# A change to a kernel

A Trainium2 kernel in Tile. Each change is traced through the code before it is run; then its result is given, and at the end why.

## The inputs

From the reference program:

~~~python
D_MODEL = 1024
BATCH = 1
SEQ = 2048
DEPTH = 2
DEC_BATCH = 8
DEC_SEQ = 1
PAST_LEN = 2048
PAGE_SIZE = 128
N_A_LAYERS = DEPTH // 2
N_B_LAYERS = DEPTH - N_A_LAYERS
E_A = D_MODEL
GROUP_CH = 16
N_GROUPS = E_A // GROUP_CH
P_STATE = 64
N_HEADS = 16
HEAD_DIM = D_MODEL // N_HEADS
E_B = N_HEADS * HEAD_DIM
Q_BLOCK = 128
SB_BIAS_INIT = -7.0
EPS = 1e-6
kernel_name = 'yoco_s5_stickbreak_decoder_step'
F32 = jnp.float32
~~~

The reference program's inputs, by name, type and shape:

~~~text
x_prompt: float32 [1, 2048, 1024]
x_sample: float32 [8, 1, 1024]
c_prompt: float32 [1, 1024]
c_sample: float32 [8, 1024]
state_ssm_re: float32 [1, 8, 64, 64]
state_ssm_im: float32 [1, 8, 64, 64]
cache_k: float32 [160, 128, 16, 64]
cache_v: float32 [160, 128, 16, 64]
page_table: int32 [8, 16]
g_pre_a: float32 [1, 1024]
g_post_a: float32 [1, 1024]
w_mod_a: float32 [1, 1024, 3072]
b_mod_a: float32 [1, 3072]
w_in_a: float32 [1, 1024, 2048]
lam_re: float32 [1, 64, 64]
lam_im: float32 [1, 64, 64]
log_dt: float32 [1, 64]
bmat_re: float32 [1, 64, 64, 16]
bmat_im: float32 [1, 64, 64, 16]
cmat_re: float32 [1, 64, 16, 64]
cmat_im: float32 [1, 64, 16, 64]
d_skip: float32 [1, 1024]
w_glu: float32 [1, 1024, 1024]
b_glu: float32 [1, 1024]
w_out_a: float32 [1, 1024, 1024]
g_kv: float32 [1024]
w_mod_kv: float32 [1024, 2048]
b_mod_kv: float32 [2048]
w_kv: float32 [1024, 2048]
g_pre_b: float32 [1, 1024]
g_post_b: float32 [1, 1024]
w_mod_b: float32 [1, 1024, 3072]
b_mod_b: float32 [1, 3072]
w_in_b: float32 [1, 1024, 2048]
sb_bias: float32 [1, 16]
w_out_b: float32 [1, 1024, 1024]
~~~

## The kernel

This version passes the check below. Parts that the changes do not touch are left out, as marked.

~~~python
from contextlib import ExitStack
import numpy as np
import concourse.bass as bass
import concourse.tile as tile
from concourse import mybir
FT = mybir.dt.float32
FR = mybir.dt.float32r
BF = mybir.dt.bfloat16
I32 = mybir.dt.int32
AF = mybir.ActivationFunctionType
OP = mybir.AluOpType
PSUM = bass.MemoryType.PSUM
DRAM = bass.MemoryType.DRAM
D = 1024
SEQ = 2048
NS = 8
NG = 64
GC = 16
PS = 64
NH = 16
HD = 64
NPG = 16
KT = 8
NGP = NG // 2
CH = 256
NC1 = SEQ + NS
EPS = 1e-6
# ... lines 28 to 33 stand in the diff
    def __init__(self, tc, ins, outs, scr):
        self.tc, self.nc, self.I, self.O, self.scr = tc, tc.nc, ins, outs, scr
    def mm(self, out, lhsT, rhs, start, stop):
        self.nc.tensor.matmul(out, lhsT, rhs, start=start, stop=stop, skip_group_check=True)
    def tr(self, out, in_):
        n = in_.shape[0]
        b = in_.start_partition()
        self.nc.tensor.transpose(out, in_, self.idf[b:b + n, b:b + n])
    def rsqrt(self, pool, ss, n, m, tag):
        nc = self.nc
        v = pool.tile([128, m], FT, tag=tag + "v", name="rsv")[:n]
        y = pool.tile([128, m], FT, tag=tag + "y", name="rsy")[:n]
        t = pool.tile([128, m], FT, tag=tag + "t", name="rst")[:n]
        nc.vector.tensor_scalar(v, ss, 1.0 / D, EPS, OP.mult, OP.add)
        nc.vector.tensor_scalar(y.bitcast(I32), v.bitcast(I32), -0.5, 1597463007.0, OP.mult, OP.add)
        for _ in range(3):
            nc.vector.scalar_tensor_tensor(t, y, -0.5, y, OP.mult, OP.mult)
            nc.vector.tensor_tensor(t, t, v, OP.mult)
            nc.vector.scalar_tensor_tensor(y, t, 1.5, y, OP.add, OP.mult)
        return y
    def pool(self, ctx, name, bufs=1, side="left"):
        return ctx.enter_context(self.tc.tile_pool(name=name, bufs=bufs, side=side, reuse_waits="tile"))
# ... lines 56 to 62 stand in the diff
                with tc.tile_pool(name="ps", bufs=2, space=PSUM) as self.ps:
                    self.nC = 2
                    self.consts()
                    self.rp = ctx.enter_context(tc.tile_pool(name="rp", bufs=3))
                    self.wr = {"w0": self.pool(ctx, "wr0")}
                    self.phase_a1()
                    self.wr["w1"] = self.pool(ctx, "wr1")
                    self.phase_a2(c)
                with tc.tile_pool(name="ps1", bufs=5, space=PSUM, reuse_waits="tile") as self.ps:
# ... lines 72 to 74 left out
            self.ps = ctx.enter_context(tc.tile_pool(name="ps2", bufs=2, space=PSUM, reuse_waits="tile"))
            self.phase_b2()
    def consts(self):
# ... lines 78 to 89 left out
        nc.vector.tensor_reduce(self.sel4, self.idf.rearrange("p (a b) -> p a b", a=4), axis=mybir.AxisListType.X, op=OP.add)
        self.idb = cp.tile([128, 128], BF, name="idb")
        nc.vector.tensor_copy(self.idb, self.idf)
        self.msk = cp.tile([128, 256], BF, name="msk")
        nc.vector.memset(self.msk, -1e30)
        nc.gpsimd.affine_select(out=self.msk, in_=self.msk, pattern=[[1, 256]], base=0, channel_multiplier=-1,
                                compare_op=OP.is_ge, fill=0.0)
        self.zero = cp.tile([128, 1], FT, name="zero")
        nc.vector.memset(self.zero, 0.0)
        self.one = cp.tile([128, 1], FT, name="one")
        nc.vector.memset(self.one, 1.0)
    def psA(self):
        return self.ps.tile([128, 512], FT, tag="A", name="psA")
    def psB(self):
        return self.ps.tile([128, 2, 512], FT, tag="B", name="psB")
# ... lines 105 to 111 stand in the diff
        o = 0
        self.vo = {}
        for n, k in (("b_mod_a", 24), ("b_mod_kv", 16), ("b_mod_b", 24), ("g_pre_a", 8), ("g_kv", 8),
                     ("g_pre_b", 8), ("b_glu", 8), ("g_post_a", 8), ("g_post_b", 8)):
            nc.gpsimd.dma_start(rows[o:o + k], dram(I[n], 0, [[128, k], [1, 128]]))
            self.vo[n] = o
            o += k
        p = self.psC()
        self.tr(p[:, :112], rows)
        self.vT = self.cp.tile([128, 112], FT, name="vT")
        nc.vector.tensor_copy(self.vT, p[:, :112])
    def silu_c(self, pool):
        nc, I = self.nc, self.I
# ... lines 125 to 130 left out
        nc.vector.scalar_tensor_tensor(sg, sg, 1.0, c, OP.add, OP.mult)
        p = self.psC()
        self.tr(p[:, :72], sg)
        self.cT = self.cp.tile([128, KT, 32], FT, name="cT")
        nc.vector.memset(self.cT, 0.0)
        nc.vector.tensor_copy(self.cT[:, :, 0:9], p[:, :72].rearrange("p (n k) -> p k n", k=KT))
    def mod_wide(self, pool, w, c0, width, kparts):
        nc = self.nc
        ncols = w.shape[-1]
        p = self.psA()[:, :width]
        step = KT // kparts
        for q in range(kparts):
            wt = pool.tile([128, step, width], FT, tag="mw", name="mw", bufs=4)
            nc.sync.dma_start(wt, dram(w, q * step * 128 * ncols + c0, [[ncols, 128], [128 * ncols, step], [1, width]]))
            for s in range(step):
                k = q * step + s
                g = k % 4
                self.mm(p[32 * g:32 * g + 32, :], self.cT[:, k, :], wt[:, s, :], k < 4, k >= 4)
        m = pool.tile([128, width], FT, tag="msb", name="msb")
        nc.scalar.activation(m, p, AF.Copy)
        nf = width // 128
        p = self.psC()
        for f in range(nf):
            self.mm(p[:, f * 9:(f + 1) * 9], m[:, f * 128:(f + 1) * 128], self.sel[:, 0:9], True, True)
        return p[:, :9 * nf].rearrange("p (f n) -> p f n", n=9)
    def mod_finish(self, p, dst, f0, nf, b_mod, g, one):
        nc = self.nc
        d = dst[:, f0:f0 + nf, :]
# ... lines 159 to 165 left out
    def mods_later(self, pool, todo):
        nc = self.nc
        jobs = [(j, f) for j in todo for f in range(KT)]
        def load(j, f):
            w, c0 = j[0], j[1]
# ... lines 171 to 177 left out
        def finish(m, j, f):
            p = self.psC()[:, :9]
            self.mm(p, m, self.sel[:, 0:9], True, True)
            w, c0, dst, b, g, one, gd = j
# ... lines 182 to 186 left out
                r = self.rp.tile([128, 512], FT, tag="wraw", name="mrow")[:9]
# ... lines 188 to 190 left out
        late = None
        for i, (j, f) in enumerate(jobs):
# ... lines 193 to 203 left out
            late = (m, j, f)
# ... lines 205 to 207 left out
    def s5_params(self, pool, pool2):
        nc, I, cp = self.nc, self.I, self.cp
        V = nc.vector
# ... lines 211 to 274 left out
        for cc in (-1 / 5040, 1 / 120, -1 / 6):
# ... lines 276 to 278 left out
        for cc in (1 / 40320, -1 / 720, 1 / 24, -0.5):
# ... lines 280 to 294 left out
        W = t((128, 2, NGP))
# ... lines 296 to 401 left out
    def kpad_zero(self, pool):
        nc = self.nc
        zz = pool.tile([128, 112], FT, name="zz")
# ... lines 405 to 407 left out
    def s5_prep(self, gp):
        nc, sp = self.nc, self.sp
        V, G = nc.vector, nc.gpsimd
# ... lines 411 to 415 left out
        B = P[:, 18:50].rearrange("p (r c) -> p r c", r=2)
# ... lines 417 to 426 left out
        x1, x2 = tile_([128, 2, 16, 16], "A", 2), tile_([128, 2, 16, 16], "B", 2)
# ... lines 428 to 442 left out
    def s5_mats(self, gp, P, EP, tab, F9):
        nc, sp = self.nc, self.sp
        V, G = nc.vector, nc.gpsimd
# ... lines 446 to 454 left out
        kt = tile_([64, 128], "kt")
# ... lines 456 to 465 left out
    def s5_first(self, gp, P, wE, T, tab, F9):
        nc, sp = self.nc, self.sp
        V, G = nc.vector, nc.gpsimd
# ... lines 469 to 472 left out
        us = dram(self.uS, gp * 2 * 128, [[8, 16], [128, 2], [1, 8]])
# ... lines 474 to 506 left out
    def s5_second(self, gp, T, U, F9, S):
        nc, sp = self.nc, self.sp
# ... lines 509 to 518 left out
    def s5_states(self, pool):
        nc, O = self.nc, self.O
# ... lines 521 to 554 left out
            raw = self.rp.tile([128, 4, width], FT, tag="wraw", name="wraw")
# ... lines 556 to 567 left out
    def x_block(self, xp, xr, cb):
        nc, I = self.nc, self.I
        xt = []
        ss = xp.tile([128, 4], FT, tag="ss", name="ss", bufs=2)
        for i in range(4):
# ... lines 573 to 575 left out
            jk = xp.tile([128, D], BF, tag="h", name="jk", bufs=2)
            nc.scalar.activation(jk, x, AF.Square, accum_out=ss[:, i:i + 1])
            xt.append(x)
        rs = self.rsqrt(xp, ss, 128, 4, "rs")
# ... lines 580 to 599 left out
    def phase_a1(self):
        nc, tc, I, cp = self.nc, self.tc, self.I, self.cp
        self.W = {}
# ... lines 603 to 606 left out
        self.x1 = self.scr("x1", [NC1, D])
        self.gD = self.scr("gD", [2, 9, D])
        with ExitStack() as c1:
# ... lines 610 to 617 left out
            W = lambda slot: self.split_w(wp, I["w_in_a"], 2 * D, slot * 128, 128)
# ... lines 619 to 663 left out
        for c0, n in (((0, 512),) if cb < 3 else ((0, 256), (256, 264))):
# ... lines 665 to 680 left out
    def linears(self, wp, ep, w):
        I = self.I
        W = lambda slot: self.split_w(wp, I["w_in_a"], 2 * D, slot * 128, 128)
        for half in range(2):
# ... lines 685 to 697 left out
        for _ in units:
            pass
    def s5_units(self):
        a = self.s5_mats(*self.s5_prep(0))
        prev = None
        for gp in range(NGP):
# ... lines 704 to 708 left out
            prev = cur
# ... lines 710 to 714 left out
        I, o = self.I, self.vo
# ... lines 716 to 718 left out
        for half in range(2):
# ... lines 720 to 728 left out
        for _ in mods:
            pass
    def sample_cols(self, pool, xs, sc, sh, hhi, hlo, cols, extra=None):
        nc = self.nc
        ss = pool.tile([8, 1], FT, tag="sss", name="sss")
        nc.scalar.activation(self.rp.tile([128, D], BF, tag="wraw", name="jk")[:8], xs, AF.Square, accum_out=ss)
        rs = self.rsqrt(pool, ss, 8, 1, "rss")
        nc.vector.tensor_scalar(xs, xs, rs, None, OP.mult)
        p = self.psC()
        for k in range(KT):
            self.tr(p[:, k * 8:(k + 1) * 8], xs[:, k * 128:(k + 1) * 128])
        pv = p[:, :64].rearrange("p (k s) -> p k s", s=8)
        for s_, b_, hi, lo in ([(sc, sh, hhi, hlo)] + ([extra] if extra else [])):
            t = pool.tile([128, KT, 8], FT, tag="sct", name="sct")
            nc.vector.tensor_mul(t, pv, s_[:, :, 1:9])
            nc.vector.tensor_add(t, t, b_[:, :, 1:9])
            nc.vector.tensor_copy(hi[:, :, cols], t)
            nc.vector.tensor_sub(lo[:, :, cols], t, hi[:, :, cols].bitcast(FT))
    def slots(self, slot):
        return [f"{slot}{g}{k}" for k in range(KT) for g in "hl"]
    def stage_w(self, slot, w, ncols, c0):
        nc = self.nc
        his, los = [], []
        for k in range(KT):
            his.append(self.wr[slot].tile([128, D], FR, tag=f"{slot}h{k}", name=f"{slot}h{k}"))
            los.append(self.wr[slot].tile([128, D], FR, tag=f"{slot}l{k}", name=f"{slot}l{k}"))
        self.W[slot] = his, los
        def load():
            for k in range(KT):
                for a in range(2):
                    raw = self.rp.tile([128, 512], FT, tag="wraw", name="wraw")
                    nc.sync.dma_start(raw, dram(w, k * 128 * ncols + c0 + a * 512, [[ncols, 128], [1, 512]]))
                    s = slice(a * 512, a * 512 + 512)
                    nc.scalar.activation(his[k][:, s], raw, AF.Copy)
                    nc.vector.tensor_sub(los[k][:, s], raw, his[k][:, s].bitcast(FT))
                    yield
        return load()
    def load_w(self, *a):
        for _ in self.stage_w(*a):
            pass
    def fm_r(self, out, whi, wlo, c, hhi, hlo):
        n = 3 * KT
        i = 0
        for k in range(KT):
            for a, b in ((whi, hhi), (whi, hlo), (wlo, hhi)):
                self.mm(out, a[k][:, c], b[:, k], i == 0, i == n - 1)
                i += 1
    def tm_r(self, out, M, hhi, hlo, cols, whi, wlo):
        n = 3 * KT
        i = 0
        for k in range(KT):
            for a, b in ((hhi, whi), (hhi, wlo), (hlo, whi)):
# ... lines 781 to 805 stand in the diff
    def phase_a2(self, outer):
        nc, tc, I = self.nc, self.tc, self.I
        with ExitStack() as c2:
            xp = self.pool(c2, "a2x", side="right")
            yp = self.pool(c2, "a2y", side="right")
            c3 = c2.enter_context(ExitStack())
            gp = self.pool(c3, "a2g", side="right")
            rp = self.pool(c3, "a2r", side="right")
# ... lines 814 to 816 left out
            mods = self.mods_later(rp, [
# ... lines 818 to 821 left out
                (wb, 2 * D, self.mg[1], o["b_mod_b"] + 16, o["g_post_b"], 0.0, self.gD[1])])
            Ga = xp.tile([128, D], FT, name="Ga")
            nc.sync.dma_start(Ga, dram(self.gD, 0, [[0, 128], [1, D]]))
            bg = self.vo["b_glu"]
            def gate_in(H, jj):
                n = 264 if (H, jj) == (0, 0) else 256
                hi = gp.tile([128, KT, 264], FR, tag="ghi", name="ghi")
                lo = gp.tile([128, KT, 264], FR, tag="glo", name="glo")
                ts = []
                for k in range(KT):
# ... lines 832 to 835 left out
                    ts.append(t)
# ... lines 837 to 839 left out
            self.load_w("w1", I["w_out_a"], D, 0)
            for c, (H, jj) in enumerate(todo):
                n = 264 if c == 0 else 256
                yhi = yp.tile([128, KT, 264], FR, tag="yhi", name="yhi")
                ylo = yp.tile([128, KT, 264], FR, tag="ylo", name="ylo")
                hi, lo, ts = g
                for f in range(KT):
                    z = yp.tile([128, 264], FT, tag="z", name="z", bufs=2)
                    self.load_cols(z, self.zT, f, H, jj)
                    p = self.psA()[:, :n]
                    self.fm_r(p, *self.W["w0"], slice(f * 128, f * 128 + 128), hi[:, :, :n], lo[:, :, :n])
# ... lines 851 to 867 left out
                for q in range(2):
                    off = (H * 1024 + 2 * jj + q) * D
                    rows = [[8 * D, 128], [1, D]]
# ... lines 871 to 889 left out
    def norm_rows(self, t):
        nc, xp = self.nc, self.xp
        xt = []
        ss = xp.tile([128, 2], FT, tag="ss", name="ss")
# ... lines 894 to 896 left out
            nc.scalar.activation(self.rp.tile([128, D], BF, tag="wraw", name="jk"), x, AF.Square, accum_out=ss[:, i:i + 1])
            xt.append(x)
        rs = self.rsqrt(xp, ss, 128, 2, "rs")
# ... lines 900 to 907 left out
    def norm_cols(self, t, xt, mods, keep=None, kept=False):
        nc, xp, hp = self.nc, self.xp, self.hp
# ... lines 910 to 934 left out
    def phase_b1(self):
        nc, tc, I, O = self.nc, self.tc, self.I, self.O
        self.kT = self.scr("kT", [NH, 2 * HD, SEQ])
        self.qT = self.scr("qT", [NH // 2, HD, 4, SEQ])
        self.qs = self.scr("qs", [NS, D])
        self.zbT = self.scr("zbT", [D, NC1])
        self.xnT = self.scr("xnT", [D, SEQ])
        with ExitStack() as c:
            hp1 = self.pool(c, "b1h1", side="right")
            op = self.pool(c, "b1o", 2, side="right")
            sp = self.pool(c, "b1s", side="right")
# ... lines 946 to 982 left out
            late = []
            def k_block(f, t, n, h):
# ... lines 985 to 993 left out
                if late:
                    k_rows(*late.pop())
                late.append((f, t, kf))
            def v_block(i, t, h):
                M = 128 if i < 2 else 8
                p = [self.psA(), self.psA()]
                self.tm_r(p, M, *h, slice(i * 128, i * 128 + M), *self.W["w1"])
                for a in range(2):
                    v = op.tile([128, 512], FT, tag="v", name="v")[:M]
                    nc.scalar.activation(v, p[a][:M], AF.Copy)
                    dst = dram(O["p_v"], (t * 256 + i * 128) * D + a * 512, [[D, 128], [1, 512]]) if i < 2 else \
                        dram(O["s_v"], a * 512, [[D, 8], [1, 512]])
                    nc.sync.dma_start(dst, v)
            def sample_rows(dst):
                for half in range(2):
                    ps = self.psC()
                    for fi in range(4):
                        self.tr(ps[:8, fi * 128:fi * 128 + 128], scol[:, half * 4 + fi])
                    qo = op.tile([128, 512], FT, tag="v", name="qo")
                    nc.scalar.activation(qo[:8], ps[:8], AF.Copy)
                    nc.sync.dma_start(dram(dst, half * 512, [[D, 8], [1, 512]]), qo[:8])
            scol = hp1.tile([128, KT, 8], FT, name="scol")
            steps = [(ps, t) for ps in range(2) for t in range(8)]
            mods = (self.mb, self.mkv)
            h = self.h0
            self.load_w("w1", I["w_in_b"], 2 * D, D)
            total = 8 * 2 * NPG + 6
            done = [0, 0]
            def more():
                done[0] += 1
                while done[1] < total * done[0] // (13 * 16):
                    done[1] += 1
                    next(units, None)
            for s, (ps, t) in enumerate(steps):
                n = 264 if t == 1 else 256
                nxt = steps[s + 1] if s + 1 < 16 else None
                cols = iter(())
                for f in range(KT):
                    next(cols, None)
                    (k_block if ps else q_block)(f, t, n, h)
                    if s > 1:
                        more()
                    if f == 0 and nxt:
                        xt = self.norm_again(nxt[1]) if nxt[0] and nxt[1] else self.norm_rows(nxt[1])
                    if f == (2 if ps else 3) and nxt:
                        cols, *nh = self.norm_cols(nxt[1], xt, mods[nxt[0]], None if nxt[0] else op, nxt[0] and nxt[1])
# ... lines 1040 to 1047 stand in the diff
                    self.load_w("w0", I["w_kv"], 2 * D, 0)
                if ps == 0:
                    for f in range(KT):
                        next(cols, None)
                        z_block(f, t, n, h)
                        if s > 1:
                            more()
                else:
                    for i in range(3 if t == 1 else 2):
                        for _ in range(4):
                            if s > 1:
                                more()
                        for _ in range(2):
                            next(cols, None)
                        v_block(i, t, h)
                for _ in cols:
                    pass
                if nxt:
                    h = nh
                if (ps, t) == (0, 7):
                    self.load_w("w1", I["w_kv"], 2 * D, D)
            for _ in units:
                pass
    def sample_setup(self):
        nc, I, cp = self.nc, self.I, self.cp
# ... lines 1073 to 1076 left out
        self.sbias = cp.tile([128, NH], FT, name="sbias")
        nc.sync.dma_start(self.sbias, dram(I["sb_bias"], 0, [[0, 128], [1, NH]]))
        self.scolb = cp.tile([128, 1], FT, name="scolb")
        nc.sync.dma_start(self.scolb, dram(I["sb_bias"], 0, [[0, 8], [1, 16], [1, 1]]))
        self.wsD = self.scr("wsD", [NS, 128, NPG * NH])
    def page(self, dst, cache, s, pg, c0, width):
# ... lines 1083 to 1085 left out
        if len(self.page_dmas) >= 8:
            info = mybir.DependencyInfo(mybir.DependencyClass.NoSync, mybir.DependencyReason.SCHED_ONLY)
            for i in ld:
                self.tc.add_manual_dep(i.ins, self.page_dmas[-8], info, reason="registers")
        d = nc.sync.dma_start(dst, cache[bass.ds(r, 1)].rearrange("a p h d -> (a p) (h d)")[:, c0:c0 + width])
        self.page_dmas.append(d.ins.name)
    def sample_keys(self, sp):
        nc, I = self.nc, self.I
# ... lines 1094 to 1109 left out
        for _ in chain:
            yield
    def sample_weights(self, sp, s, zs):
# ... lines 1113 to 1135 left out
        for a in range(2):
            self.mm(p[:, a:a + 1], E[:, a * 8:a * 8 + 8].rearrange("p g h -> p (g h)"), self.one[:1], True, True)
        Ec = sp.tile([128, 2], FT, tag="Ec", name="Ec")
# ... lines 1139 to 1141 left out
        yield
# ... lines 1143 to 1145 left out
        ws = sp.tile([128, NPG, NH], FT, tag="zs", name="ws", bufs=2)
        nc.scalar.activation(ws.rearrange("p g h -> p (g h)"), p[:, :256], AF.Copy)
        nc.sync.dma_start(self.wsD[s], ws.rearrange("p g h -> p (g h)"))
        yield
    def sample_vals(self, sp):
        nc, I = self.nc, self.I
        for r in range(2):
            W = sp.tile([128, 4, NPG * NH + 16], FT, tag="W", name="W")
            nc.gpsimd.memset(W[:, :, NPG * NH:], 0.0)
            nc.sync.dma_start(W[:, :, :NPG * NH], dram(self.wsD, r * 4 * 128 * 256, [[256, 128], [128 * 256, 4], [1, 256]]))
            for half in range(2):
                zb = sp.tile([128, 4, 4], FT, tag="zbs", name="zbs")
                nc.sync.dma_start(zb, dram(self.zbT, half * 512 * NC1 + SEQ + r * 4, [[NC1, 128], [128 * NC1, 4], [1, 4]]))
                p = self.psA()
                for pg in range(NPG):
                    vps = []
                    for s in range(4):
                        vp = sp.tile([128, 512], FT, tag="vp", name="vp", bufs=8)
                        self.page(vp, I["cache_v"], r * 4 + s, pg, half * 512, 512)
                        vps.append(vp)
                    for s in range(4):
                        self.mm(p[s * 32:s * 32 + 32], W[:, s, pg * 16:pg * 16 + 32], vps[s], pg == 0, pg == NPG - 1)
                    yield
                m = self.rp.tile([128, 8, HD], FT, tag="wraw", name="m")
                nc.vector.tensor_mul(m, p.rearrange("p (h d) -> p h d", h=8),
                                     self.sel[:, half * 8:half * 8 + 8, None].to_broadcast([128, 8, HD]))
                mf = m.rearrange("p h d -> p (h d)")
                p = self.psC()
                for k in range(4):
                    self.mm(p[:, k * 4:k * 4 + 4], mf[:, k * 128:k * 128 + 128], self.sel4, True, True)
                ys = sp.tile([128, 2, 16], FR, tag="ys", name="ys")
                nc.vector.tensor_mul(zb, zb, p[:, :16].rearrange("p (k s) -> p k s", k=4))
                zf = zb.rearrange("p k s -> p (k s)")
                nc.vector.tensor_copy(ys[:, 0], zf)
                nc.vector.tensor_sub(ys[:, 1], zf, ys[:, 0].bitcast(FT))
                for i in range(2):
# ... lines 1182 to 1199 stand in the diff
        for b in range(2):
            self.nc.sync.dma_start(t[b * HD:b * HD + HD].bitcast(FT),
# ... lines 1202 to 1247 stand in the diff
                    last = diag and b + w == n
                    z = self.psZ()[:, :w]
                    self.mm(z, qq[:, q], x[:, b:b + w], True, False)
                    self.mm(z, ql[:, q], x[:, b:b + w], False, not last)
# ... lines 1252 to 1270 stand in the diff
                    wT[h] = ap.tile([128, 8, 256], FT, tag="wT", name="wT", bufs=3)
                for a in ((0, 1) if par is None else (par,)):
                    nn = n - 128 if par is None and a == 0 else n
                    so = 512 * a if par is None else 0
                    for b in range(0, nn // 128, 4):
                        nb = min(4, nn // 128 - b)
                        p = self.psC()
                        for i in range(nb):
                            self.tr(p[:, i * 128:i * 128 + 128], s[:, so + (b + i) * 128:so + (b + i) * 128 + 128])
                        nc.scalar.activation(wT[h][:, b:b + nb, a * 128:a * 128 + 128],
                                             p[:, :nb * 128].rearrange("p (b q) -> p b q", b=nb), AF.Copy)
                if late:
                    late.pop()()
                if par != 0 and h % 2:
                    wt = wT[h - 1], wT[h]
                    late.append(lambda: vals(u, wt))
# ... lines 1287 to 1380 stand in the diff
        'b_mod_kv', 'w_kv', 'g_pre_b', 'g_post_b', 'w_mod_b', 'b_mod_b', 'w_in_b', 'sb_bias', 'w_out_b']
_OUTS = [('y_prompt', (1, SEQ, D)), ('y_sample', (NS, 1, D)), ('p_ssm_re', (1, 1, NG, PS)),
         ('p_ssm_im', (1, 1, NG, PS)), ('p_k', (1, SEQ, NH, HD)), ('p_v', (1, SEQ, NH, HD)),
         ('s_ssm_re', (1, NS, NG, PS)), ('s_ssm_im', (1, NS, NG, PS)), ('s_k', (NS, 1, NH, HD)),
         ('s_v', (NS, 1, NH, HD))]
def kernel(**inputs):
    import concourse.bacc as _bacc
    from concourse.bass_utils import run_bass_kernel_spmd as _run
    nc = _bacc.Bacc("TRN2", target_bir_lowering=False, num_devices=1)
    arrays, ins, outs = {}, {}, {}
    for name in _INS:
        a = np.ascontiguousarray(inputs[name])
        arrays[f"in_{name}"] = a
        ins[name] = nc.dram_tensor(f"in_{name}", a.shape, mybir.dt.from_np(a.dtype), kind="ExternalInput").ap()
    for name, shape in _OUTS:
        outs[name] = nc.dram_tensor(f"out_{name}", shape, FT, kind="ExternalOutput").ap()
    with tile.TileContext(nc) as tc:
        def scr(name, shape, dt=FT):
            return tc.dram_tile(shape, dt, name=name)
        Kern(tc, ins, outs, scr).run()
    r = _run(nc, [arrays], core_ids=[0])
    return tuple(r.results[0][f"out_{name}"] for name, _ in _OUTS)
~~~

## The check

Each version is built for the chip and then run in the instruction-level simulator with its race detector on. The run must end, and the outputs must be finite and agree with the reference within bounds. A version can fail by a data race, a semaphore race, a deadlock, NaN or inf, wrong values, a read of memory that it has not written, or a refusal by the build. The simulator fills memory that was never written with NaN and refuses most reads of bytes that still belong to an earlier tile. Tile gives a tile its slot at its first write; tiles of one tag take their slots in the order in which the code first writes them, while other ready work may be reordered; a deadlock over slots is found when the kernel is built.

## Change 1, to the kernel above

~~~diff
--- before.py
+++ after.py
@@ -28,6 +28,8 @@
 PW = 196
 HS = 4
 LAG = 3
+GROUPS = ((3, 2), (7, 6), (5, 4), (1,), (0,))
+OUT_STEPS = 15
 def dram(ap, offset, dims):
     return bass.AP(tensor=ap.tensor, offset=ap.offset + offset, ap=[list(d) for d in dims])
 class Kern:
@@ -56,7 +58,6 @@
     def run(self):
         with ExitStack() as ctx:
             tc = self.tc
-            self.turn = 1
             self.turns, self.X, self.V, self.Q = {}, {}, {}, {}
             self.cp = ctx.enter_context(tc.tile_pool(name="cp", bufs=1))
             with ExitStack() as c:
@@ -105,7 +106,7 @@
     def psC(self):
         return self.ps.tile([128, 512], FT, tag="C", name="psC", bufs=self.nC)
     def psZ(self):
-        return self.ps.tile([128, 512], FT, tag="Z", name="psZ", bufs=3)
+        return self.ps.tile([128, 512], FT, tag="Z", name="psZ", bufs=2)
     def vectors(self, pool):
         nc, I = self.nc, self.I
         rows = pool.tile([112, 128], FT, name="vrows")
@@ -781,25 +782,21 @@
                 for h in range(2):
                     self.mm(out[h][:M], a[:, k, cols], b[k][:, h * 512:h * 512 + 512], i == 0, i == n - 1)
                 i += 1
-    def out_proj(self, xpool, M, yhi, ylo, cols, whi, wlo, x, G, dst, two=False):
+    def out_proj(self, xpool, M, yhi, ylo, cols, whi, wlo, x, G, dst):
         x = x[:M]
         nc = self.nc
-        self.turn ^= 1
-        if not two:
-            p = self.psB()
-            p = [p[:, 0], p[:, 1]]
-        else:
-            p = [self.psZ(), self.psZ()] if self.turn else [self.psA(), self.psA()]
+        p = self.psB()
+        p = [p[:, 0], p[:, 1]]
         self.tm_r(p, M, yhi, ylo, cols, whi, wlo)
         ss = xpool.tile([128, 2], FT, tag="ss", name="ss")[:M]
         for h in range(2):
-            jk = (self.rp.tile([128, 512], BF, tag="wraw", name="jk") if two else xpool.tile([128, 512], BF, tag="jk", name="jk"))[:M]
+            jk = xpool.tile([128, 512], BF, tag="jk", name="jk")[:M]
             nc.scalar.activation(jk, p[h][:M], AF.Square, accum_out=ss[:, h:h + 1])
         nc.vector.tensor_add(ss[:, 0:1], ss[:, 0:1], ss[:, 1:2])
         rs = self.rsqrt(xpool, ss[:, 0:1], M, 1, "rs")
         for h in range(2):
             c = slice(h * 512, h * 512 + 512)
-            xo = self.rp.tile([128, 512], FT, tag="wraw", name="xo")[:M] if two else xpool.tile([128, 512], FT, tag="xo", name="xo")[:M]
+            xo = xpool.tile([128, 512], FT, tag="xo", name="xo")[:M]
             nc.vector.scalar_tensor_tensor(xo, p[h][:M], rs, G[:M, c], OP.mult, OP.mult)
             (nc.vector if h else nc.gpsimd).tensor_add(x[:, c], x[:, c], xo)
         nc.sync.dma_start(dst, x)
@@ -1040,8 +1037,10 @@
                 if late:
                     k_rows(*late.pop())
                 if s == 15:
-                    self.load_x(0, 0)
-                    self.load_q(0, 0)
+                    self.load_x(0, 0, 1024)
+                    self.load_v(0, 0, 1024)
+                    self.load_q(0, GROUPS[0][0])
+                    self.load_q(0, GROUPS[0][1])
                 if t == 1:
                     sample_rows(O["s_k"] if ps else self.qs)
                 if (ps, t) == (0, 7):
@@ -1182,18 +1181,20 @@
                     nc.sync.dma_start(dram(self.yT, i * D * NC1 + half * 512 * NC1 + SEQ + r * 4, [[NC1, 128], [128 * NC1, 4], [1, 4]]),
                                       ys[:, i].bitcast(FT).rearrange("p (k s) -> p k s", k=4))
     def rot(self, kind, shape, dt=FR):
-        first, n = {"X": (0, 6), "V": (6, 3), "Q": (9, 2), "s": (11, 4), "y": (15, 1), "o": (0, 9)}[kind]
+        first, n = {"X": (0, 6), "V": (6, 3), "Q": (9, 2), "s": (11, 4), "y": (15, 1), "o": (0, 4)}[kind]
         i = self.turns.get(kind, 0)
         self.turns[kind] = i + 1
         return self.wr["w0"].tile(shape, dt, tag=self.slots("w0")[first + i % n], name=kind)
-    def load_x(self, hp, half):
-        nc = self.nc
+    def load_x(self, hp, half, width):
         for h in (2 * hp, 2 * hp + 1):
             t = self.rot("X", [128, 1024])
-            nc.sync.dma_start(t.bitcast(FT), dram(self.kT, h * 128 * SEQ + half * 1024, [[SEQ, 128], [1, 1024]]))
+            self.nc.sync.dma_start(t[:, :width].bitcast(FT),
+                                   dram(self.kT, h * 128 * SEQ + half * 1024, [[SEQ, 128], [1, width]]))
             self.X[h, half] = t
+    def load_v(self, hp, half, width):
         t = self.rot("V", [128, 8, 128], FT)
-        nc.sync.dma_start(t, dram(self.O["p_v"], half * 1024 * D + hp * 128, [[D, 128], [128 * D, 8], [1, 128]]))
+        self.nc.sync.dma_start(t[:, :width // 128], dram(self.O["p_v"], half * 1024 * D + hp * 128,
+                                                         [[D, 128], [128 * D, width // 128], [1, 128]]))
         self.V[hp, half] = t
     def load_q(self, hp, m):
         t = self.rot("Q", [128, 4, 256])
@@ -1202,46 +1203,51 @@
                                    dram(self.qT, hp * HD * 4 * SEQ + m * 256, [[4 * SEQ, HD], [SEQ, 4], [1, 256]]))
         for a in range(2):
             self.Q[2 * hp + a, m] = (t[:, a], t[:, 2 + a])
+    def plan_b2(self):
+        us, jobs, qs, starts = [], [], {}, []
+        for g in GROUPS:
+            starts.append(len(us))
+            for hp in range(NH // 2):
+                for half in ((1, 0) if g[0] >= 4 else (0,)):
+                    i0 = len(us)
+                    for m in g:
+                        for h in (2 * hp, 2 * hp + 1):
+                            for par in ((None,) if half == m // 4 and m % 4 < 2 else range(2)):
+                                qs.setdefault((hp, m), [len(us), 0])[1] = len(us)
+                                us.append((hp, m, half, h, par, min((2 * m + (par is None or par) + 1) * 128 - half * 1024, 1024)))
+                    jobs.append((hp, half, max(u[5] for u in us[i0:]), i0, len(us) - 1))
+        return us, jobs, list(qs.items()), starts
     def phase_b2(self):
         nc, tc, I, O = self.nc, self.tc, self.I, self.O
         self.yT = self.scr("yT", [2, D, NC1])
+        X, V, Q = self.X, self.V, self.Q
+        us, jobs, qs, starts = self.plan_b2()
+        NU = len(us)
         with ExitStack() as c:
             rows = self.pool(c, "b3r", side="right")
             ap = self.pool(c, "b2a", side="right")
             c2 = c.enter_context(ExitStack())
             sp = self.pool(c2, "b2s", side="right")
-            samples = self.sample_vals(sp)
-            wload = self.stage_w("w1", I["w_out_b"], D, 0)
-            X, V, Q = self.X, self.V, self.Q
-            def front(u):
+            def score(u):
                 hp, m, half, h, par, n = u
                 qq, ql = Q[h, m]
                 x = X[h, half]
                 s = self.rot("s", [128, 1024], FT)
-                cc = ap.tile([128, 1028], FT, tag="cc", name="cc", bufs=LAG + 2)
+                cc = ap.tile([128, 1028], FT, tag="cc", name="cc", bufs=3)
                 bias = self.sbias[:, h:h + 1]
                 if par is None:
                     for a in range(2):
                         q = slice(a * 128, a * 128 + 128)
                         L = n if a else n - 128
-                        z = self.psZ()
-                        zz = z[:, :n]
+                        zz = self.psZ()[:, :n]
                         self.mm(zz, qq[:, q], x[:, :n], True, False)
                         self.mm(zz, ql[:, q], x[:, :n], False, False)
                         self.mm(zz[:, L - 128:n], self.idb, self.msk[:, :n - L + 128], False, True)
                         nc.scalar.activation(s[:, a * 512:a * 512 + n], zz, AF.Sigmoid, scale=0.125, bias=bias)
                     N = 2 * n + 2
-                    v3 = lambda t, o: t[:, :N].rearrange("p (a n) -> p a n", a=2)[:, :, o:o + n]
-                    s3 = s.rearrange("p (a n) -> p a n", a=2)[:, :, :n]
                     nc.gpsimd.memset(cc[:, n:N:n + 1], 1.0)
-                    nc.gpsimd.tensor_scalar(v3(cc, 0), s3, -1.0, 1.0, OP.mult, OP.add)
-                    for a in range(2):
-                        rev = cc[:, a * (n + 1):a * (n + 1) + n][:, ::-1]
-                        nc.vector.tensor_tensor_scan(rev, rev, zero.to_broadcast([128, n]), 1.0, OP.mult, OP.add)
-                    nc.vector.tensor_mul(s3, s3, v3(cc, 1))
-                    for a in range(2):
-                        carry[h, a] = cc[:, a * (n + 1):a * (n + 1) + 1]
-                    return s
+                    nc.gpsimd.tensor_scalar(v3(cc, n, 0), s3(s, n), -1.0, 1.0, OP.mult, OP.add)
+                    return s, cc
                 diag = half * 1024 + n == (2 * m + par + 1) * 128
                 q = slice(par * 128, par * 128 + 128)
                 for b, w in {640: ((0, 384), (384, 256))}.get(n, [(b, min(512, n - b)) for b in range(0, n, 512)]):
@@ -1252,19 +1258,37 @@
                     if last:
                         self.mm(z[:, w - 128:w], self.idb, self.msk[:, :128], False, True)
                     nc.scalar.activation(s[:, b:b + w], z, AF.Sigmoid, scale=0.125, bias=bias)
+                nc.gpsimd.memset(cc[:, n:n + 1], 1.0)
                 nc.gpsimd.tensor_scalar(cc[:, :n], s[:, :n], -1.0, 1.0, OP.mult, OP.add)
-                if diag:
-                    nc.gpsimd.memset(cc[:, n:n + 1], 1.0)
-                    init = 1.0
-                else:
-                    prev = carry[h, par]
-                    nc.vector.tensor_copy(cc[:, n:n + 1], prev)
-                    init = prev
-                rev = cc[:, 0:n][:, ::-1]
-                nc.vector.tensor_tensor_scan(rev, rev, zero.to_broadcast([128, n]), init, OP.mult, OP.add)
-                nc.vector.tensor_mul(s[:, :n], s[:, :n], cc[:, 1:n + 1])
-                carry[h, par] = cc[:, 0:1]
-                return s
+                return s, cc
+            s3 = lambda s, n: s.rearrange("p (a n) -> p a n", a=2)[:, :, :n]
+            v3 = lambda t, n, o: t[:, :2 * n + 2].rearrange("p (a n) -> p a n", a=2)[:, :, o:o + n]
+            def weigh(u, s, cc):
+                hp, m, half, h, par, n = u
+                own = n - n // 128 * 3 // 8 * 128
+                if par is None:
+                    for a in range(2):
+                        rev = cc[:, a * (n + 1):a * (n + 1) + n][:, ::-1]
+                        nc.vector.tensor_tensor_scan(rev, rev, zero.to_broadcast([128, n]), 1.0, OP.mult, OP.add)
+                    w, v = s3(s, n), v3(cc, n, 1)
+                    if half:
+                        for a in range(2):
+                            carry[h, m, a] = ap.tile([128, 1], FT, tag="car", name="car", bufs=12)
+                            nc.vector.tensor_copy(carry[h, m, a], cc[:, a * (n + 1):a * (n + 1) + 1])
+                    nc.vector.tensor_mul(w[:, :, :own], w[:, :, :own], v[:, :, :own])
+                    if own < n:
+                        nc.gpsimd.tensor_mul(w[:, :, own:], w[:, :, own:], v[:, :, own:])
+                    return
+                first = half or m < 4
+                rev = cc[:, 0:n + 1][:, ::-1]
+                nc.vector.tensor_tensor_scan(rev, rev, zero.to_broadcast([128, n + 1]),
+                                             1.0 if first else carry.pop((h, m, par)), OP.mult, OP.add)
+                if half:
+                    carry[h, m, par] = ap.tile([128, 1], FT, tag="car", name="car", bufs=12)
+                    nc.vector.tensor_copy(carry[h, m, par], cc[:, 0:1])
+                nc.vector.tensor_mul(s[:, :own], s[:, :own], cc[:, 1:own + 1])
+                if own < n:
+                    nc.gpsimd.tensor_mul(s[:, own:n], s[:, own:n], cc[:, own + 1:n + 1])
             def back(u, s):
                 hp, m, half, h, par, n = u
                 if not par:
@@ -1287,94 +1311,163 @@
             def vals(u, wt):
                 hp, m, half, h, par, n = u
                 top = m >= 4 and half == 0
-                if not top:
-                    o_[0] = self.psA()
-                o = o_[0]
+                if (hp, m // 2) not in o_:
+                    o_.clear()
+                    o_[hp, m // 2] = self.ps.tile([128, 512], FT, tag="O", name="psO", bufs=1)
+                c1 = m % 2 * 256
+                o = o_[hp, m // 2][:, c1:c1 + 256]
                 v = V[hp, half]
                 nk = n // 128
                 for kt in range(nk):
                     c0 = 128 if kt == nk - 1 and (half or m < 4) else 0
                     for g in range(2):
-                        self.mm(o[g * 64:g * 64 + 64, c0:256], v[:, kt, g * 64:g * 64 + 64], wt[g][:, kt, c0:256],
+                        self.mm(o[g * 64:g * 64 + 64, c0:], v[:, kt, g * 64:g * 64 + 64], wt[g][:, kt, c0:],
                                 kt == 0 and not top, half == 0 and kt == nk - 1)
                 if half == 0:
                     y = self.rot("y", [128, 4, 256])[:, 0:2]
-                    zb = rows.tile([128, 256], FT, tag="zb", name="zb", bufs=2)
-                    nc.sync.dma_start(zb, self.zbT[hp * 128:hp * 128 + 128, m * 256:m * 256 + 256])
-                    nc.vector.tensor_mul(zb, zb, o[:, :256])
+                    zb = zbs.pop((hp, m))
+                    nc.vector.tensor_mul(zb, zb, o)
                     nc.scalar.activation(y[:, 0], zb, AF.Copy)
-                    nc.vector.tensor_sub(y[:, 1], zb, y[:, 0].bitcast(FT))
-                    nc.sync.dma_start(dram(self.yT, hp * 128 * NC1 + m * 256, [[NC1, 128], [D * NC1, 2], [1, 256]]), y.bitcast(FT))
-            zero = self.ps.tile([128, 512], FT, tag="O", name="zero", bufs=1)[:, 0:1]
+                    rest.append(lambda: gated(hp, m, zb, y))
+            def gated(hp, m, zb, y):
+                nc.vector.tensor_sub(y[:, 1], zb, y[:, 0].bitcast(FT))
+                nc.sync.dma_start(dram(self.yT, hp * 128 * NC1 + m * 256, [[NC1, 128], [D * NC1, 2], [1, 256]]), y.bitcast(FT))
+            def loads(i):
+                while nx[0] < len(jobs):
+                    hp, half, width, first, last = jobs[nx[0]]
+                    if nx[0] >= 3 and jobs[nx[0] - 3][4] >= i or first > i + 24:
+                        break
+                    nx[0] += 1
+                    self.load_x(hp, half, width)
+                while nq[0] < len(qs):
+                    (hp, m), (first, last) = qs[nq[0]]
+                    if nq[0] >= 2 and qs[nq[0] - 2][1][1] >= i or first > i + 16:
+                        break
+                    nq[0] += 1
+                    self.load_q(hp, m)
+                while nv[0] < len(jobs):
+                    hp, half, width, first, last = jobs[nv[0]]
+                    if nv[0] >= 3 and jobs[nv[0] - 3][4] + LAG + 2 >= i or first > i + 20:
+                        break
+                    nv[0] += 1
+                    self.load_v(hp, half, width)
+            def flush(*gens):
+                for g in gens:
+                    for _ in g:
+                        pass
+            zero = self.ps.tile([128, 512], FT, tag="zero", name="zero", bufs=1)[:, 0:1]
             nc.vector.memset(zero, 0.0)
-            carry, wT, o_, late = {}, {}, [None], []
-            us = []
-            for hp in range(NH // 2):
-                for m in range(8):
-                    for half in ((1, 0) if m >= 4 else (0,)):
-                        for h in (2 * hp, 2 * hp + 1):
-                            for par in ((None,) if half == m // 4 and m % 4 < 2 else range(2)):
-                                us.append((hp, m, half, h, par, min((2 * m + (par is None or par) + 1) * 128 - half * 1024, 1024)))
-            pend = []
-            NU = len(us) // 8
+            carry, wT, o_, late, zbs, rest = {}, {}, {}, [], {}, []
+            nx, nv, nq = [1], [1], [2]
+            samples = self.sample_vals(sp)
+            wload = self.stage_w("w1", I["w_out_b"], D, 0)
+            first = {v[0]: k for k, v in qs}
+            pend, scored = [], None
+            ready, outs, left = [], iter(()), 0
+            gi = -1
+            sw = starts[2]
             for i, u in enumerate(us):
                 hp, m, half, h, par, n = u
-                if i % NU == 0:
-                    self.load_x(hp, 1)
-                if i % NU == 28 and hp < 7:
-                    self.load_x(hp + 1, 0)
-                if not par and h % 2 == 0 and half == (1 if m >= 4 else 0) and (hp, m) != (7, 7):
-                    self.load_q(*((hp, m + 1) if m < 7 else (hp + 1, 0)))
-                pend.append((u, front(u)))
+                if i in starts:
+                    gi += 1
+                    if gi >= 2:
+                        left = sum(v[5] * (2 if v[4] is None else 1) for v, k in zip(us, range(NU))
+                                   if starts[gi] <= k < (starts + [NU])[gi + 1])
+                if i in first:
+                    t = zbs[first[i]] = rows.tile([128, 256], FT, tag="zb", name="zb", bufs=4)
+                    nc.sync.dma_start(t, self.zbT[hp * 128:hp * 128 + 128, m * 256:m * 256 + 256])
+                s, cc = score(u)
+                pend.append((u, s))
+                loads(i + 1)
+                if scored:
+                    weigh(*scored)
+                scored = u, s, cc
+                if rest:
+                    rest.pop()()
+                if gi < 2:
+                    if i * 64 // (sw - 8) < (i + 1) * 64 // (sw - 8):
+                        next(samples, None)
+                    if i % 8 == 5:
+                        next(wload, None)
+                    if i == sw - 1:
+                        flush(samples, wload)
+                        c2.close()
+                        xp = self.pool(c, "b3x", side="right")
+                        self.Gb = xp.tile([128, D], FT, name="Gb")
+                        nc.sync.dma_start(self.Gb, dram(self.gD, 9 * D, [[0, 128], [1, D]]))
+                        tiles = [16] + [2 * mm + a for mm in GROUPS[0] for a in range(2)]
+                        outs, steps = self.out_tiles(rows, xp, tiles), OUT_STEPS * len(tiles)
+                else:
+                    if i == starts[gi] + 8:
+                        t = [2 * mm + a for mm in GROUPS[gi - 1] for a in range(2)]
+                        tiles.extend(t)
+                        steps += OUT_STEPS * len(t)
+                    cols = n * (2 if par is None else 1)
+                    k = -(-steps * cols // left)
+                    left -= cols
+                    for _ in range(min(k, steps)):
+                        next(outs, None)
+                        steps -= 1
                 if len(pend) > LAG:
                     back(*pend.pop(0))
-                if (i + 1) * 13 // 60 > i * 13 // 60:
-                    next(samples, None)
-                if i % 16 == 5:
-                    next(wload, None)
-                if i % 40 == 20 and hp == 7:
-                    for g in (samples, wload):
-                        for _ in g:
-                            pass
-                    c2.close()
-                    xp = self.pool(c, "b3x", side="right")
-                    self.turns["o"] = 2
-                    ins = [self.out_rows(xp, 0)]
-            self.out_tile(rows, xp, 0, *ins.pop())
+            weigh(*scored)
             for x in pend:
                 back(*x)
             late.pop()()
-            ins.append(self.out_rows(xp, 1))
-            for i in range(1, 16):
-                if i < 15:
-                    ins.append(self.out_rows(xp, i + 1))
-                if i == 8:
-                    self.out_samples(rows, xp)
-                self.out_tile(rows, xp, i, *ins.pop(0))
-    def out_rows(self, xp, i):
+            rest.pop()()
+            tiles.extend(2 * GROUPS[-1][0] + a for a in range(2))
+            flush(outs)
+    def out_tiles(self, rows, xp, tiles):
+        late = None
+        while tiles:
+            t = tiles.pop(0)
+            M = 128 if t < 16 else 8
+            y = [xp.tile([128, KT, M], FR, tag=f"o{a}{M}", name=f"o{a}{M}") for a in range(2)]
+            for a in range(2):
+                self.nc.sync.dma_start(y[a].bitcast(FT), dram(self.yT, a * D * NC1 + t * 128, [[NC1, 128], [128 * NC1, KT], [1, M]]))
+            x = xp.tile([128, D], FT, tag="x", name="x", bufs=2)[:M]
+            self.nc.sync.dma_start(x, self.x1[t * 128:t * 128 + M])
+            G = self.Gb
+            if M == 8:
+                G = xp.tile([128, D], FT, tag="x", name="x", bufs=2)
+                self.nc.sync.dma_start(G[:8], self.gD[1, 1:9])
+            yield
+            if late:
+                next(late)
+            yield
+            if late:
+                next(late, None)
+            yield
+            p = [self.psA(), self.psA()]
+            whi, wlo = self.W["w1"]
+            i = 0
+            for k in range(KT):
+                for a, b in ((0, whi), (0, wlo), (1, whi)):
+                    for h in range(2):
+                        self.mm(p[h][:M], y[a][:, k], b[k][:, h * 512:h * 512 + 512], i < 2, i >= 46)
+                        i += 1
+                    if i % 4 == 0 and i < 48:
+                        yield
+            late = self.out_end(rows, t, M, p, x, G)
+            yield
+        for _ in late:
+            pass
+    def out_end(self, rows, t, M, p, x, G):
         nc = self.nc
-        if i == 0:
-            self.Gb = xp.tile([128, D], FT, name="Gb")
-            nc.sync.dma_start(self.Gb, dram(self.gD, 9 * D, [[0, 128], [1, D]]))
-        y = [self.rot("o", [128, KT, 128]) for _ in range(2)]
-        for a in range(2):
-            nc.sync.dma_start(y[a].bitcast(FT), dram(self.yT, a * D * NC1 + i * 128, [[NC1, 128], [128 * NC1, KT], [1, 128]]))
-        x = xp.tile([128, D], FT, tag="x", name="x", bufs=2)
-        nc.sync.dma_start(x, self.x1[i * 128:i * 128 + 128])
-        return y, x
-    def out_tile(self, rows, xp, i, y, x):
-        self.out_proj(rows, 128, y[0], y[1], slice(0, 128), *self.W["w1"], x, self.Gb,
-                      dram(self.O["y_prompt"], i * 128 * D, [[D, 128], [1, D]]), True)
-    def out_samples(self, rows, xp):
-        nc = self.nc
-        y = self.rot("y", [128, 2, KT, 8])
-        for a in range(2):
-            nc.sync.dma_start(y[:, a].bitcast(FT), dram(self.yT, a * D * NC1 + SEQ, [[NC1, 128], [128 * NC1, KT], [1, 8]]))
-        t = [self.rot("Q", [128, D], FT) for _ in range(2)]
-        nc.sync.dma_start(t[0][:8], self.gD[1, 1:9])
-        nc.sync.dma_start(t[1][:8], self.x1[SEQ:NC1])
-        self.out_proj(rows, 8, y[:, 0], y[:, 1], slice(0, 8), *self.W["w1"], t[1], t[0],
-                      dram(self.O["y_sample"], 0, [[D, 8], [1, D]]), True)
+        dst = dram(self.O["y_prompt"], t * 128 * D, [[D, 128], [1, D]]) if M == 128 else dram(self.O["y_sample"], 0, [[D, 8], [1, D]])
+        ss = rows.tile([128, 2], FT, tag="ss", name="ss")[:M]
+        for h in range(2):
+            jk = self.rp.tile([128, 512], BF, tag="wraw", name="jk")[:M]
+            nc.scalar.activation(jk, p[h][:M], AF.Square, accum_out=ss[:, h:h + 1])
+        yield
+        nc.vector.tensor_add(ss[:, 0:1], ss[:, 0:1], ss[:, 1:2])
+        rs = self.rsqrt(rows, ss[:, 0:1], M, 1, "rs")
+        for h in range(2):
+            c = slice(h * 512, h * 512 + 512)
+            xo = self.rp.tile([128, 512], FT, tag="wraw", name="xo")[:M]
+            nc.vector.scalar_tensor_tensor(xo, p[h][:M], rs, G[:M, c], OP.mult, OP.mult)
+            nc.gpsimd.tensor_add(x[:, c], x[:, c], xo)
+        nc.sync.dma_start(dst, x)
 _INS = ['x_prompt', 'x_sample', 'c_prompt', 'c_sample', 'state_ssm_re', 'state_ssm_im', 'cache_k', 'cache_v',
         'page_table', 'g_pre_a', 'g_post_a', 'w_mod_a', 'b_mod_a', 'w_in_a', 'lam_re', 'lam_im', 'log_dt',
         'bmat_re', 'bmat_im', 'cmat_re', 'cmat_im', 'd_skip', 'w_glu', 'b_glu', 'w_out_a', 'g_kv', 'w_mod_kv',
~~~

### Trace

1. Hunks in order.
 - Constants: GROUPS and OUT_STEPS are added.
 - run: `self.turn` is dropped.
 - psZ: three bufs become two.
 - out_proj: the `two` path is dropped.
 - phase_b1, s == 15: load_x, load_v and two load_q calls.
 - rot: "o" shrinks to 4. load_x and load_v take a width.
 - plan_b2: new list of units, jobs, Q spans and group starts.
 - phase_b2: front is split into score and weigh. Carries become tiles, tag "car", 12 bufs. vals puts two m in one PSUM bank, tag "O". gated is deferred through `rest`. loads paces X, V and Q. The main loop interleaves out_tiles.
 - out_tiles and out_end replace the row functions.

2. PSUM count in phase_b2. Before: A 2, Z 3, "O" 1 (the zero tile), C `self.nC`. After: A 2, Z 2, "O" 1, "zero" 1, C the same. The bank count is unchanged, so space closes whatever nC is.

3. Unit list by hand.
 - Group 0 (3,2): half 0 only, par 0 and 1, n = 896, 1024, 640, 768. That is 8 units per hp, 64 in all.
 - Group 1 (7,6): 8 units in half 1, then 8 in half 0, per hp. 128 units, starts[2] = 192.
 - Group 2 (5,4): 4 par-None units in half 1 (n = 512, 256), then 8 in half 0. 96 units, starts[3] = 288.
 - Groups 3 and 4: two par-None units per hp, 16 each. starts[4] = 304, NU = 320.
 Job 0 has width 1024, which matches the phase_b1 calls load_x(0, 0, 1024) and load_v(0, 0, 1024). Q's first two entries are (0,3) and (0,2), as loaded there.

4. Do the operand loads arrive before use, without overrunning a slot? X has 6 slots, three jobs. Job j loads once `jobs[nx[0] - 3][4] >= i` fails, that is after score of job j-3's last unit. Job 3 loads at the end of i = 7 and is first read at 24. Q has two slots: in group 1, (hp+1,7) loads at the end of relative unit 11 and is read at 16. (hp+1,6) loads after 15 and is read at 20. In group 2, (hp+1,4) loads after 11, first read 14. V waits LAG + 2 units beyond, and vals of unit k is issued in iteration k + 4. Closed.

5. s and cc slots. score(i) takes s slot i mod 4; back(i-4) was issued at the end of iteration i-1. cc has three bufs, and only i and i-1 are live. Closed by `weigh(*scored)` running one unit behind.

6. The scan. `rev = cc[:, 0:n + 1][:, ::-1]` starts at cc[n] = 1.0 (memset in score), multiplies by the initial value, and leaves the carry in cc[n]. The weights then use cc[1:n+1]. For own: n = 1024 gives 640, n = 256 gives 256. The GpSimd operands are SBUF tiles, so legal. Carries: 8 live per hp in group 1, 12 bufs, popped in half 0 under the same (h, m, par). Arithmetic holds.

7. The shared "O" bank in vals. The tile is [128, 512] FT, exactly one 2 KiB bank, and `c1 = m % 2 * 256` gives m = 7 columns 256-511 and m = 6 columns 0-255. Is there an open accumulation for both at once? Group 1, hp 0:
 - half 1, m = 7: kt 0 has start true, and partials land in columns 256-511.
 - half 1, m = 6: kt 0 has start true on the same partitions g*64..g*64+63.
 - half 0, m = 7: `top` is true, so no start; it must add to its half-1 partial.
 The Trainium skill's PSUM page says a first_mm clears the written bits of the whole 2 KiB bank on the written quadrants. m = 6's start therefore clears m = 7's bits, and m = 7's half-0 matmul at kt 0 overwrites instead of adding. The half-1 contribution of m = 7 is lost, and of m = 5 in group 2 as well. Groups 0, 3 and 4 finish each m before the next start, so they are unharmed. This is a finite wrong result, with no error raised by itself.

8. Deferred gated work through `rest`. The loop does `if rest: rest.pop()()` before back, and vals appends at the end of an iteration. Steady state: unit 3 is passed to back at iteration 6, vals runs in back(4) at iteration 7, gated at 8. One append per pop, closed inside the loop. zb has 4 bufs: in group 3, zb k is allocated at 2k and gated by 2k+6, and reuse comes at 2k+8. Closed. y has one slot, and each gated precedes the next vals there.

9. Does the tail drain `rest`? LAG = 3, so pend holds 317, 318, 319 after iteration 319.
 - Iteration 318: back(315), odd head, appends late(315).
 - Iteration 319: rest is popped before back; then back(316) pops late, so vals(315) appends gated for hp 5. rest = [hp5].
 - Tail: back(317) finds late empty and appends late(317). back(318) runs vals(317): rest = [hp5, hp6]. back(319) appends late(319).
 - `late.pop()()` runs vals(319): rest = [hp5, hp6, hp7].
 - `rest.pop()()` runs once, taking hp7 only.
 So gated for (hp 5, m 0) and (hp 6, m 0) is never issued. Its `nc.sync.dma_start(dram(self.yT, hp * 128 * NC1 + m * 256, ...` is the only prompt-column writer printed for those rows: yT rows 640-895, columns 0-255, both halves hi and lo.

10. Who reads those bytes? `tiles.extend(2 * GROUPS[-1][0] + a for a in range(2))` adds tiles 0 and 1, and `flush(outs)` runs them. Each loads `dram(self.yT, a * D * NC1 + t * 128, [[NC1, 128], [128 * NC1, KT], [1, M]])` with k = 5 and 6 included. sample_vals writes only columns from SEQ on. So the DMA for y reads never-written scratch, NaN in the simulator. The matmuls for all output columns of rows 0-255 of y_prompt read y.

11. Could the build stop first? out_tiles yields 3 + 11 + 1 = 15 per tile, matching OUT_STEPS, so the generator is never exhausted before tiles.extend. Tile 16 takes both "x" slots (x and G). Tile 6's x then waits for the last read of G in tile 16's `out_end`, which is coded after it but depends on nothing of tile 6, so it can go ahead: no cycle. The "y" slots at the tail: y of hp5 and hp6 have no later reader, so they are freed after the activation. Pool order: c2 holds only sp on top when closed, then xp opens. No refusal is seen. Callers of out_proj lie in left-out lines.

12. Weighing. Two faults are certain on every schedule. The bank-sharing fault loses partials of m = 7 and m = 5, finite. The undrained `rest` leaves yT unwritten, and the loads of yT for the first two tiles of y_prompt read NaN. NaN is met on the way, ahead of any comparison of finite values. A report of the unwritten read itself is the near alternative. Forecast: failure with NaN.

Verdict before the run: it produces NaN or inf (chance of passing: 3 in 100).

### Result

The version produced NaN or inf.

~~~text
NonfiniteError: yT_24043 has 32768 nan elements, 25%
~~~

## Trying a fix

Step 9 found it; step 10 names the reader. The 32768 NaN are `k` 5 and 6 of one [128, KT, 128] load, 2 of 8, hence 25%. The tail must pop `rest` after every `back`. Step 7's fault, still hidden, needs one start per bank.

~~~diff
--- before.py
+++ after.py
@@ -1311,5 +1311,5 @@
             def vals(u, wt):
                 hp, m, half, h, par, n = u
-                top = m >= 4 and half == 0
+                fresh = (hp, m // 2) not in o_
                 if (hp, m // 2) not in o_:
                     o_.clear()
@@ -1323,5 +1323,5 @@
                     for g in range(2):
                         self.mm(o[g * 64:g * 64 + 64, c0:], v[:, kt, g * 64:g * 64 + 64], wt[g][:, kt, c0:],
-                                kt == 0 and not top, half == 0 and kt == nk - 1)
+                                kt == 0 and fresh, half == 0 and kt == nk - 1)
                 if half == 0:
                     y = self.rot("y", [128, 4, 256])[:, 0:2]
@@ -1414,4 +1414,6 @@
             for x in pend:
                 back(*x)
+                if rest:
+                    rest.pop()()
             late.pop()()
             rest.pop()()
~~~

In the tail, `gated` for hp 5, 6 and 7 now runs once each, before the next `vals` takes the single "y" slot. Only the first m of a bank starts; the second m finds its columns' bits clear, overwrites at kt 0, then adds, so m = 7 and m = 5 keep their partials. No slot or bank is added. The risk is a further value or order fault in unseen lines. Chance of passing: 80 in 100.

The patched version passed the check.

The patched version passed, though it was not run on a chip. It cures the fault and gives up no printed part of the change. "The tail must pop `rest` after every `back`" is too strong: the code needs every entry issued before `flush(outs)`. "one start per bank" is two, one per `g`, in different quadrants. No run tested the `fresh` lines alone, so step 7's fault is not proven by a run.

## Why change 1 failed

Every deferred store must be issued before its reader is; that comes from the code, and the NaN is the simulator's filling of unwritten memory. Before the change `vals` issued the `yT` store itself and gave each m its own `psA` tile. A chip would be harmed too: it would multiply whatever the scratch held. For step 7: while a partial sum is open, no other group may issue a matmul with `start` true in its bank and quadrants.

The trace in hindsight. Step 9 decided it, with step 10's naming of the reader; both hold, and so does step 11's count of 15 yields per tile.

Step 7's fault follows from the Trainium skill's PSUM page, but the run stopped on the NaN before any comparison could show it. The patched version does not have it: `fresh` lets only the first m in the tile start. The build doubt in step 11 is settled, since the build went through. Step 11 left the callers of `out_proj` open as left-out lines; the passing run met no trouble there.

To carry over. When a store is deferred into a list that a loop drains one entry per trip, run the pipeline's tail by hand and compare the entries left in the list by the last in-loop pop, and those appended after it, with the pops that follow before the reader is issued.
